# A change to a kernel

A Trainium2 kernel in raw Bass. Each change is traced through the code before it is run; then its result is given, and at the end why.

## The inputs

From the reference program:

~~~python
D_MODEL = 1024
BATCH = 1
SEQ = 256
DEPTH = 2
CHUNK = 64
Q_BLOCK = 128
ROPE_THETA = 10000.0
EPS = 1e-6
A_HEADS = 4
A_HEAD_DIM = 64
A_V_DIM = 2 * A_HEAD_DIM
B_HEADS = 8
B_KV_HEADS = 2
B_HEAD_DIM = 64
WINDOW = 128
WINDOW_CHUNKS = WINDOW // CHUNK
A_Q = A_HEADS * 2 * A_HEAD_DIM
A_K = A_HEADS * 2 * A_HEAD_DIM
A_V = A_HEADS * A_V_DIM
B_Q = B_HEADS * B_HEAD_DIM
B_K = B_KV_HEADS * B_HEAD_DIM
B_V = B_KV_HEADS * B_HEAD_DIM
L0_IN = A_Q + A_K + A_V + B_Q + B_K + B_V
L0_OUT = A_V + B_Q
L0_SPLIT = (A_Q, A_Q + A_K, A_Q + A_K + A_V, A_Q + A_K + A_V + B_Q,
            A_Q + A_K + A_V + B_Q + B_K)
C_HEADS = 16
C_Q_RANK = 256
C_KV_RANK = 128
C_NOPE = 64
C_ROPE = 32
C_V = 64
C_QK = C_NOPE + C_ROPE
C_IN = C_Q_RANK + C_KV_RANK + C_ROPE
C_OUT = C_HEADS * C_V
D_FF = 2816
N_EXPERTS = 8
TOP_K = 2
D_FF_EXPERT = 3584
kernel_name = "hybrid_diff_swa_mla_moe_trunk"
_drawn_inputs = setup_inputs
def setup_inputs(seed: int = 0) -> dict:
    key = jax.random.key(seed)
    ks = jax.random.split(key, 32)
    def w(k, shape, fan_in):
        return jax.random.normal(k, shape, jnp.float32) * fan_in ** -0.5
    def gain(k, n):
        return 1.0 + 0.05 * jax.random.normal(k, (n,), jnp.float32)
    return {
        "x": jax.random.normal(ks[0], (BATCH, SEQ, D_MODEL), jnp.float32),
        "l0_norm_attn": gain(ks[1], D_MODEL),
        "l0_w_in": w(ks[2], (D_MODEL, L0_IN), D_MODEL),
        "l0_a_q_norm": gain(ks[3], A_HEAD_DIM),
        "l0_a_k_norm": gain(ks[4], A_HEAD_DIM),
        "l0_a_lambda": 0.1 * jax.random.normal(ks[5], (4, A_HEAD_DIM), jnp.float32),
        "l0_a_subln": gain(ks[6], A_V_DIM),
        "l0_b_q_norm": gain(ks[7], B_HEAD_DIM),
        "l0_b_k_norm": gain(ks[8], B_HEAD_DIM),
        "l0_b_sinks": 0.5 * jax.random.normal(ks[9], (B_HEADS,), jnp.float32),
        "l0_w_out": w(ks[10], (L0_OUT, D_MODEL), L0_OUT),
        "l0_norm_ffn": gain(ks[11], D_MODEL),
        "l0_ffn_w_gu": w(ks[12], (D_MODEL, 2 * D_FF), D_MODEL),
        "l0_ffn_w_down": w(ks[13], (D_FF, D_MODEL), D_FF),
        "l1_norm_attn": gain(ks[14], D_MODEL),
        "l1_c_w_in": w(ks[15], (D_MODEL, C_IN), D_MODEL),
        "l1_c_q_lora_norm": gain(ks[16], C_Q_RANK),
        "l1_c_kv_lora_norm": gain(ks[17], C_KV_RANK),
        "l1_c_w_uq": w(ks[18], (C_Q_RANK, C_HEADS * C_QK), C_Q_RANK),
        "l1_c_w_ukv": w(ks[19], (C_KV_RANK, C_HEADS * (C_NOPE + C_V)), C_KV_RANK),
        "l1_c_q_norm": gain(ks[20], C_QK),
        "l1_c_k_norm": gain(ks[21], C_QK),
        "l1_c_w_out": w(ks[22], (C_OUT, D_MODEL), C_OUT),
        "l1_norm_ffn": gain(ks[23], D_MODEL),
        "l1_router": w(ks[24], (D_MODEL, N_EXPERTS), D_MODEL),
        "l1_exp_w_gu": w(ks[25], (N_EXPERTS, D_MODEL, 2 * D_FF_EXPERT), D_MODEL),
        "l1_exp_w_down": w(ks[26], (N_EXPERTS, D_FF_EXPERT, D_MODEL), D_FF_EXPERT),
    }
def setup_inputs(seed=0):
    import zlib
    import numpy as np
    out = dict(_drawn_inputs(seed))
    spreads = {}
    factors = {'l0_b_q_norm': 4.691,
     'l0_b_k_norm': 4.711,
     'l0_b_sinks': 8.0,
     'l1_c_q_lora_norm': 3.955,
     'l1_c_kv_lora_norm': 3.08,
     'l1_c_q_norm': 8.0,
     'l1_c_k_norm': 4.146}
    for name, (base, spread) in spreads.items():
        noise = np.random.default_rng([zlib.crc32(name.encode()), seed]).standard_normal(out[name].shape)
        drawn = base * np.exp(spread * noise) if base else spread * noise
        out[name] = __import__('jax').numpy.asarray(drawn.astype(out[name].dtype))
    for name, factor in factors.items():
        out[name] = (out[name] * factor).astype(out[name].dtype)
    return out
~~~

## The kernel

This version passes the check below. Parts that the changes do not touch are left out, as marked.

~~~python
import math
import numpy as np
import concourse.bass as bass
from concourse import mybir
from contextlib import ExitStack
P = 128
D = 1024
SEQ = 256
NT = SEQ // P
KC = D // P
CHUNK = 64
EPS = 1e-6
# ... lines 13 to 18 left out
C_HEADS, C_NOPE, C_ROPE, C_V = 16, 64, 32, 64
C_QK = C_NOPE + C_ROPE
# ... lines 21 to 45 left out
UQ = dense_pieces("w_uq", C_QR, C_HEADS * C_QK)
# ... lines 47 to 153 left out
def build(nc, A):
# ... lines 155 to 157 left out
    with ctx:
# ... lines 159 to 195 left out
        arena2 = sb("arena2", [P, 8192])
# ... lines 197 to 246 left out
        q1 = (hflat[:, 0:1536], arena3[:, 1024:2560])
        tab0 = tabs[:, 0:1024].rearrange("p (k t c d) -> p k t c d", k=4, t=NT, c=2)
        tab1 = tabs[:, 0:512].rearrange("p (k t c) -> p k t c", k=2, t=NT)
# ... lines 250 to 267 left out
        dve_step = sem("dve_step")
# ... lines 269 to 284 left out
        qk_normed = sem("qk_normed")
        qk_transposed = sem("qk_transposed")
# ... lines 287 to 289 left out
        qkT_copied = sem("qkT_copied")
# ... lines 291 to 295 left out
        q_squared = sem("q_squared")
# ... lines 297 to 403 left out
        def _(pool):
# ... lines 405 to 425 left out
            def build_tables(tab, g, half, lead, cos0):
                table = [rope[:, :, cos0 + j * half:cos0 + (j + 1) * half] for j in range(3)]
                for k in range(g.shape[1]):
# ... lines 429 to 432 left out
                    g0, g1 = g[:, k, lead:lead + half], g[:, k, lead + half:lead + 2 * half]
                    link(pool.tensor_tensor(c[:, :, lead:lead + half], bc(g0, 1, NT), table[0], ALU.mult))
                    link(pool.tensor_tensor(c[:, :, lead + half:lead + 2 * half], bc(g1, 1, NT), table[0], ALU.mult))
                    link(pool.tensor_tensor(s[:, :, half:2 * half], bc(g0, 1, NT), table[1], ALU.mult))
                    link(pool.tensor_tensor(s[:, :, 0:half], bc(g1, 1, NT), table[2], ALU.mult))
# ... lines 438 to 457 left out
            build_tables(lambda k: (tab1[:, k, :, 0:96], tab1[:, k, :, 96:128]), raw_gains1, 16, 64, 96)
# ... lines 459 to 461 left out
            half = C_ROPE // 2
            for t in range(NT):
# ... lines 464 to 466 left out
                cos, sin = tab1[:, 1, t, C_NOPE:C_QK], tab1[:, 1, t, 96:128]
                link(pool.tensor_tensor(tmp[:, 0:half], kr[:, half:], sin[:, 0:half], ALU.mult))
                link(pool.tensor_tensor(tmp[:, half:], kr[:, 0:half], sin[:, half:], ALU.mult))
                link(pool.tensor_tensor(out, kr, cos, ALU.mult))
                link(pool.tensor_tensor(out, out, tmp, ALU.add))
                pool.tensor_scalar(k_rope[:, t, 64:65], k_rope[:, t, 64:65], C_QK * EPS, None, ALU.add)\
# ... lines 473 to 489 left out
        def _(a):
# ... lines 491 to 687 left out
            for t in range(NT):
# ... lines 689 to 693 left out
                kb = k1[:, t, :].rearrange("p (s n) -> p s n", n=C_QK)
                o = R_OFF[R_LORA + t]
                for n in range(4):
                    src = bank(4 * t + n).rearrange("p (s n) -> p s n", n=C_NOPE + C_V)
                    a.activation(kb[:, 4 * n:4 * n + 4, 0:C_NOPE], src[:, :, 0:C_NOPE], ACT.Copy,
# ... lines 699 to 702 left out
                a.activation(k_sq.rearrange("p (s n) -> p s n", n=C_NOPE), kb[:, :, 0:C_NOPE], ACT.Square)\
# ... lines 704 to 706 left out
            def query_copies(t):
# ... lines 708 to 713 left out
                for n in range(3):
                    a.activation(q1[t][:, n * COLS:(n + 1) * COLS], bank(4 * t + n), ACT.Copy,
# ... lines 716 to 719 left out
                a.activation(q_sq, q1[t], ACT.Square).then_inc(q_squared, 1)
            def last_values():
                vb = v1[:, 1, :].rearrange("p (s n) -> p s n", n=C_V)
                o = R_OFF[R_LORA + 1]
                for n in range(4):
                    src = bank(4 + n).rearrange("p (s n) -> p s n", n=C_NOPE + C_V)
                    ins = a.activation(vb[:, 4 * n:4 * n + 4, :], src[:, :, C_NOPE:], ACT.Copy,
# ... lines 727 to 731 left out
            for t in range(NT):
                for q, dst in enumerate((kT1, qT1)):
                    for g in range(3):
                        if t == 0 and q == 1 and g == 2:
                            a.wait_ge(ms_ready, R_KQ1 + 2 * NT)
                        copy_heads(8 + 8 * t + 4 * q + g, dst[0:C_QK, 4 * g:4 * g + 4, t * P:(t + 1) * P],
                                   bank(4 * t + g)[0:C_QK, :].rearrange("p (s n) -> p s n", s=4))
# ... lines 739 to 845 left out
        def _(v):
# ... lines 847 to 890 left out
            def rotate(zt, nh, width, lead, half, cos, sin):
                s = zt.rearrange("p (s n) -> p s n", n=width)
                tmp = rope_tmp[:, 0:nh * 2 * half].rearrange("p (s n) -> p s n", n=2 * half)
                link(v.tensor_tensor(tmp[:, :, 0:half], s[:, :, lead + half:lead + 2 * half],
                                     bc(sin[:, 0:half], 1, nh), ALU.mult))
                link(v.tensor_tensor(tmp[:, :, half:2 * half], s[:, :, lead:lead + half],
                                     bc(sin[:, half:2 * half], 1, nh), ALU.mult))
                link(v.tensor_tensor(s, s, bc(cos, 1, nh), ALU.mult))
                return v.tensor_tensor(s[:, :, lead:], s[:, :, lead:], tmp, ALU.add)
# ... lines 900 to 1028 left out
            for i, (_, n, c0, c1, w) in enumerate(IN0):
                def task():
# ... lines 1031 to 1043 left out
                    for t in range(NT):
                        r = R_QK0 + 2 * q + t
                        link(rotate(chunk_heads(t, q), nh, HD, 0, HD // 2, tab0[:, tables[q], t, 0, :],
                                    tab0[:, tables[q], t, 1, :]))
                        v.wait_ge(rstd_ready, r + 1)
                        if q in (1, 3):
                            s = chunk_heads(t, q).rearrange("p (s n) -> p s n", n=HD)
                            v.tensor_tensor(s, s, bc(stat[:, R_OFF[r]:R_OFF[r] + nh], 2, HD), ALU.mult)\
                                .then_inc(qk_normed, 1)
# ... lines 1053 to 1091 left out
            for i, (name, k, c0, c1, w) in enumerate(FFN):
                def silus():
                    for t in range(NT):
                        silu_gate(k, t, w)
                        silu_up(k, t, w)
                def first_silus():
                    for t in range(NT):
                        silu_gate(k, t, w)
                    v.wait_ge(first_tile, F_UP)
                    silu_up(k, 0, w)
                    v.wait_ge(used, f0 + i + 1)
                    silu_up(k, 1, w)
                def split_act(kk, ww):
                    nj = ww // P
                    for t in range(NT):
                        s = (slice(None), slice(0, nj), slice(t * P, (t + 1) * P))
                        split_bank(X_FFN + 2 * kk + t, aT_lo[s], aT_hi[s],
                                   bank(2 + t)[:, 0:ww].rearrange("p (j n) -> p j n", j=nj))
                def acts():
                    split_act(k + 1, min(COLS, FF - (k + 1) * COLS))
                if name == "ffn_u" and c1 == KC and k:
                    after(f0 + i, silus)
                elif name == "ffn_u" and c1 == KC:
                    first_silus()
                    split_act(0, w)
                    split_ahead(f0 + i)
                elif name == "ffn_d" and transposes_act(k, c1):
                    after(f0 + i, acts)
                elif i + 1 < len(FFN):
                    after(f0 + i)
            def add_ffn(t, n):
                if t + n < 2:
                    v.wait_ge(first_tile, F_FFN + 2 * t + n)
                else:
                    v.wait_ge(used, f0 + len(FFN))
                add_residual(t, n, bank(4 + 2 * t + n))
            add_ffn(0, 0)
            add_ffn(0, 1)
            add_ffn(1, 0)
            split_half(X_NORM2, 0, 0, 0)
            split_half(X_NORM2 + 1, 0, 1, 1)
            add_ffn(1, 1)
            norm_mean(R_NORM2, 14, 0)
            split_half(X_NORM2 + 2, 1, 0, 2)
            split_half(X_NORM2 + 3, 1, 1, 3)
            norm_mean(R_NORM2, 14, 1)
            split_ahead(f0 + len(FFN) - 1)
            for t in range(NT):
                s = (slice(None), slice(0, 3), slice(t * P, (t + 1) * P))
                split_bank(X_LORA + t, hT_lo[s], hT_hi[s], bank(6 + t)[:, 0:3 * P].rearrange("p (c n) -> p c n", c=3))
                o = R_OFF[R_LORA + t]
                v.wait_ge(squared, 17 + t)
                link(v.tensor_scalar(stat[:, o:o + 1], stat[:, o:o + 1], 1.0 / C_QR, EPS, ALU.mult, ALU.add))
                v.tensor_scalar(stat[:, o + 1:o + 2], stat[:, o + 1:o + 2], 1.0 / C_KVR, EPS, ALU.mult, ALU.add)\
                    .then_inc(ms_ready, 1)
            for n in range(2):
                split_ahead(first(IN1) + n)
            v.wait_ge(tabs_built, 2)
            half = C_ROPE // 2
            def key_sums(t):
                r = R_KQ1 + t
                s = stat[:, R_OFF[r]:R_OFF[r] + C_HEADS]
                v.wait_ge(squared, 19 + t)
                v.wait_ge(key_rotated, t + 1)
                link(v.tensor_reduce(s, k_sq.rearrange("p (s n) -> p s n", n=C_NOPE), AX.X, ALU.add))
                v.tensor_scalar(s, s, k_rope[:, t, 64:65], 1.0 / C_QK, ALU.add, ALU.mult).then_inc(ms_ready, 1)
            def key_heads(t):
                r = R_KQ1 + t
                s = stat[:, R_OFF[r]:R_OFF[r] + C_HEADS]
                kb = k1[:, t, :].rearrange("p (s n) -> p s n", n=C_QK)
                v.wait_ge(rstd_ready, r + 1)
                v.tensor_tensor(kb[:, :, 0:C_NOPE], kb[:, :, 0:C_NOPE], bc(s, 2, C_NOPE), ALU.mult)
                v.tensor_tensor(kb[:, :, C_NOPE:], bc(k_rope[:, t, 0:C_ROPE], 1, C_HEADS), bc(s, 2, C_ROPE), ALU.mult)\
                    .then_inc(qk_normed, 1)
            def values(t):
                vb = v1[:, t, :].rearrange("p (s n) -> p s n", n=C_V)
                o = R_OFF[R_LORA + t]
                for n in range(4):
                    src = bank(4 * t + n).rearrange("p (s n) -> p s n", n=C_NOPE + C_V)
                    v.wait_ge(k_ready, 4 * t + n + 1)
                    ins = v.tensor_scalar(vb[:, 4 * n:4 * n + 4, :], src[:, :, C_NOPE:], stat[:, o + 1:o + 2], None,
                                          ALU.mult)
                ins.then_inc(v_copied, 1)
            def query_heads(t):
                r = R_KQ1 + NT + t
                v.wait_ge(q_squared, t + 1)
                link(v.tensor_reduce(stat[:, R_OFF[r]:R_OFF[r] + C_HEADS],
                                     q_sq.rearrange("p (s n) -> p s n", n=C_QK), AX.X, ALU.add))
                mean_square(r, 1.0 / C_QK)
                rotate(q1[t], C_HEADS, C_QK, C_NOPE, half, tab1[:, 0, t, 0:96], tab1[:, 0, t, 96:128])\
                    .then_inc(qk_normed, 1)
            def transposed_heads(t, q):
                g = 3
                copy_heads(8 + 8 * t + 4 * q + g, (kT1, qT1)[q][0:C_QK, 4 * g:4 * g + 4, t * P:(t + 1) * P],
                           bank(4 * t + g)[0:C_QK, :].rearrange("p (s n) -> p s n", s=4))
            for t in range(NT):
                v.wait_ge(rstd_ready, R_LORA + t + 1)
                if t == 0:
                    values(t)
                key_sums(t)
                if t == 0:
# ... lines 1193 to 1202 stand in the diff
                query_scale(t, 0, R_KQ1 + NT + t, C_HEADS, C_QK ** -0.5)
            transposed_heads(1, 1)
            attention(16, "C", [first(UQ) + i for i in range(len(UQ))])
            split_h(X_MERGE1)
            def copy_half(g):
                v.wait_ge(transposed, X_NORM3 + 2 * g + 2)
                v.tensor_copy(x_cols[:, 4 * g:4 * g + 4, P:2 * P], bank(2 + g).rearrange("p (c n) -> p c n", c=4))\
                    .then_inc(x_copied_odd, 1)
            residual(OUT1, F_OUT1, lambda: copy_half(0))
            norm_mean(R_NORM3, 20, 0)
            copy_half(1)
            L = rt[:, 32:48]
            Lt = L.rearrange("p (t e) -> p t e", t=NT)
            norm_mean(R_NORM3, 20, 1)
            v.wait_ge(routed, 1)
            v.tensor_copy(logits_T, bank(4)[:, 0:SEQ]).then_inc(logits_out, 1)
            v.wait_ge(moe_loaded, 64)
            v.wait_ge(tabs_built, 3)
            v.wait_ge(folded, 1)
            v.wait_ge(rstd_ready, R_NORM3 + NT)
            o = R_OFF[R_NORM3]
            link(v.tensor_tensor(Lt, bank(5)[:, 0:NT * NE].rearrange("p (t e) -> p t e", t=NT),
                                 bc(stat[:, o:o + NT], 2, NE), ALU.mult))
            link(v.tensor_reduce(rt[:, 48:50], Lt, AX.X, ALU.max))
            v.tensor_tensor(rt[:, 16:32].rearrange("p (t e) -> p t e", t=NT), Lt, bc(rt[:, 48:50], 2, NE),
                            ALU.subtract).then_inc(router_step, 1)
            gt = rt[:, 64:192].rearrange("p (t e f) -> p t e f", t=NT, e=NE)
            eq = rt[:, 256:384].rearrange("p (t e f) -> p t e f", t=NT, e=NE)
            sel = rt[:, 192:208]
            gates = rt[:, 208:224]
            mine, others = bc(Lt, 3, NE), bc(Lt, 2, NE)
            link(v.tensor_tensor(gt, others, mine, ALU.is_gt))
            link(v.tensor_tensor(eq, others, mine, ALU.is_equal))
            link(v.tensor_tensor(eq, eq, bc(tie, 1, NT), ALU.mult))
            link(v.tensor_tensor(gt, gt, eq, ALU.add))
            link(v.tensor_reduce(sel.rearrange("p (t e) -> p t e", t=NT), gt, AX.X, ALU.add))
            v.tensor_scalar(sel, sel, 1.5, None, ALU.is_lt).then_inc(ranks_ready, 1)
            v.wait_ge(ranks_ready, 1)
            v.wait_ge(logit_exp, 1)
            gates3 = gates.rearrange("p (t e) -> p t e", t=NT)
            link(v.tensor_tensor(gates, rt[:, 0:16], sel, ALU.mult))
            link(v.tensor_reduce(rt[:, 52:54], gates3, AX.X, ALU.add))
            link(v.reciprocal(rt[:, 54:56], rt[:, 52:54]))
            link(v.tensor_tensor(gates3, gates3, bc(rt[:, 54:56], 2, NE), ALU.mult))
            slot = rt[:, 224:240]
            v.wait_ge(counted, 1)
            link(v.scalar_tensor_tensor(out=slot, in0=bank(6)[:, 0:16], scalar=1.0, in1=sel, op0=ALU.add, op1=ALU.mult))
            link(v.tensor_scalar(slot, slot, -1.0, None, ALU.add))
            def add_scattered(n, b, e=None):
                v.wait_ge(scattered, per(n + 1, e, 4))
                xs = x[:, n % 2, n % 4 // 2 * COLS:(n % 4 // 2 + 1) * COLS]
                v.tensor_tensor(xs, xs, bank(b), ALU.add).then_inc(scat_added, 1)
            sorted_slot, sorted_gates = rt[:, 440:456], rt[:, 456:472]
            ranks, cnt, over, ids = rt[:, 472:479], rt[:, 480:488], rt[:, 488:496], rt[:, 496:504]
            def mark_slots(i0, i1):
                n = GROUP * GROUPS_AT[i0]
                for t in range(NT):
                    v.tensor_tensor(packed[:, t, SLOT0[i0]:SLOT0[i1]].rearrange("p (e s) -> p e s", s=n),
                                    bc(iota[:, 0:n], 1, i1 - i0),
                                    bc(sorted_slot[:, 8 * t + i0:8 * t + i1], 2, n), ALU.is_equal)\
                        .then_inc(onehot_ready, 1)
            def gate_slots(i0, i1):
                n = GROUP * GROUPS_AT[i0]
                for t in range(NT):
                    s = (slice(None), t, slice(SLOT0[i0], SLOT0[i1]))
                    v.tensor_tensor(packed_gated[s].rearrange("p (e s) -> p e s", s=n),
                                    packed[s].rearrange("p (e s) -> p e s", s=n),
                                    bc(sorted_gates[:, 8 * t + i0:8 * t + i1], 2, n), ALU.mult)\
                        .then_inc(onehot_ready, 1)
            def mark_slots_loop(p):
                for t in range(NT):
                    v.tensor_tensor(onehot[:, t, :, :], bc(iota[:, 0:CAP], 1, NE),
                                    bc(sorted_slot[:, 8 * t:8 * t + NE], 2, CAP), ALU.is_equal)\
                        .then_inc(onehot_ready, 1)
                v.wait_ge(onehot_ready, 2 * MARKS + 4 * (p - 1) + 2)
                for t in range(NT):
                    v.tensor_tensor(onehot_gated[:, t, :, :], onehot[:, t, 0:NE, :],
                                    bc(sorted_gates[:, 8 * t:8 * t + 8], 2, CAP), ALU.mult).then_inc(onehot_ready, 1)
            slot_te = slot.rearrange("p (t e) -> p t e", t=NT)
            sorted_te = sorted_slot.rearrange("p (t e) -> p t e", t=NT)
# ... lines 1283 to 1381 left out
        def _(pe):
# ... lines 1383 to 1427 left out
            def attention(s0, kind, between=None):
                def scores(i):
# ... lines 1430 to 1433 left out
                    for s in range(2):
                        p = 2 * (i % 4) + s
                        for m in range(2):
# ... lines 1437 to 1440 left out
                            else:
                                q = qT1[0:C_QK, 2 * p + m, t * P:(t + 1) * P]
                                kk = kT1[0:C_QK, 2 * p + m, 0:nk]
# ... lines 1444 to 1513 left out
            for t in range(NT):
                pe.wait_ge(qk_normed, 3 + t)
# ... lines 1516 to 1569 left out
                            ins = product(out, hT_hi[:, c, t * P:(t + 1) * P], hT_lo[:, c, t * P:(t + 1) * P],
                                          w_hi[:, s, o:o + w], w_lo[:, s, o:o + w], c == 0, c == KC - 1)
                    else:
                        if c0 == 0:
                            pe.wait_ge(lo_split, X_FFN + 2 * k + t + 1)
                        last = k == FFN_CHUNKS - 1
                        for n in range(2):
                            if last and t == 1 and n == 1:
                                for g in range(2):
                                    pe.wait_ge(x_updated, 5 + g)
                                    transpose_half(x, 0, g, g)
                            for j in range(c0, c1):
                                o = (j - c0) * D + n * COLS
                                ins = product(bank(4 + 2 * t + n), aT_hi[:, j, t * P:(t + 1) * P],
                                              aT_lo[:, j, t * P:(t + 1) * P], w_hi[:, s, o:o + COLS],
                                              w_lo[:, s, o:o + COLS], k == 0 and j == 0,
                                              last and j == w // P - 1)
                            if last and t + n < 2:
                                ins.then_inc(first_tile, 1)
                    if name == "ffn_u" and c1 == KC and k == 0 and t == 0:
                        ins.then_inc(first_tile, 1)
                ins.then_inc(used, 1)
                if name == "ffn_u" and c1 == KC and k == 0:
                    transpose_act(0, 0, w)
                if name == "ffn_d" and transposes_act(k, c1):
                    for t in range(NT):
                        transpose_act(k + 1, t, min(COLS, FF - (k + 1) * COLS))
            u = first(IN1)
            piece_wait(u)
            pe.wait_ge(lo_split, X_NORM2 + 1)
            piece_products(u, 0, bank(4)[:, 0:C_IN])
            for g in range(2):
                pe.wait_ge(x_updated, 7 + g)
                transpose_half(x, 1, g, 2 + g)
            piece_wait(u + 1)
            pe.wait_ge(lo_split, X_NORM2 + 2)
            piece_products(u + 1, 0, bank(4)[:, 0:C_IN]).then_inc(first_tile, 1)
            pe.wait_ge(lo_split, X_NORM2 + 3)
            piece_products(u, 1, bank(5)[:, 0:C_IN]).then_inc(used, 1)
            def transpose_lora(t):
                pe.wait_ge(evacuated, 11 + t)
                for c in range(3):
                    ins = pe.transpose(bank(6 + t)[:, c * P:(c + 1) * P], z1[:, t, c * P:(c + 1) * P], ident[:, :])
                ins.then_inc(transposed, 1)
            transpose_lora(0)
            pe.wait_ge(lo_split, X_NORM2 + 4)
            piece_products(u + 1, 1, bank(5)[:, 0:C_IN]).then_inc(used, 1)
            u = first(UKV)
            piece_wait(u)
            for t in range(NT):
                if t:
                    pe.wait_ge(lo_split, X_LORA + NT)
                else:
                    pe.wait_ge(lo_split, X_LORA + 1)
                for n in range(4):
                    if t == 0 and n == 2:
                        transpose_lora(1)
                    o = n * COLS
                    ins = product(bank(4 * t + n), hT_hi[:, 2, t * P:(t + 1) * P], hT_lo[:, 2, t * P:(t + 1) * P],
                                  w_hi[:, u % SLOTS, o:o + COLS], w_lo[:, u % SLOTS, o:o + COLS], True, True)
                ins.then_inc((first_tile, used)[t], 1)
            for t in range(NT):
                pe.wait_ge((v_copied, v_ready)[t], 1)
                for n in range(len(UQ)):
                    u = first(UQ) + n
                    piece_wait(u)
                    for c in range(C_QR // P):
                        o = c * COLS
                        ins = product(bank(4 * t + n), hT_hi[:, c, t * P:(t + 1) * P], hT_lo[:, c, t * P:(t + 1) * P],
                                      w_hi[:, u % SLOTS, o:o + COLS], w_lo[:, u % SLOTS, o:o + COLS],
                                      c == 0, c == C_QR // P - 1)
                    if t:
                        ins.then_inc(used, 1)
                    elif n == len(UQ) - 1:
                        ins.then_inc(first_tile, 1)
            def transpose_heads1(t, src):
                for g in range(4):
                    for j in range(4):
                        hd = 4 * g + j
                        ins = pe.transpose(bank(4 * t + g)[0:C_QK, j * P:(j + 1) * P],
# ... lines 1650 to 1659 stand in the diff
                    transpose_heads1(t, q1[t])
            def last_heads():
                transpose_heads1(1, q1[1])
                pe.wait_ge(qkT_ready, 16)
                pe.wait_ge(qkT_copied, 8)
            attention(16, "C", last_heads)
            transpose_h(lambda t: pe.wait_ge(merged, 3 + t))
            project(OUT1, out_bank, ready_merged(X_MERGE1), True, lambda: first_halves(9, (0, 2)))
            for t in range(NT):
                pe.wait_ge(x_updated, 11 + t)
                transpose_half(x, t, 1, 2 * t + 1)
            pe.wait_ge(x_copied, 2)
            pe.wait_ge(x_copied_odd, 2)
            for j in range(2):
                for q in range(4):
                    c = 2 * q + j
                    ins = pe.matmul(PS[GROUP * q:GROUP * (q + 1), 4, 0:SEQ], rw_gained[:, c, :], x_cols[:, c, :],
                                    start=j == 0, stop=j == 1)
            ins.then_inc(routed, 1)
            pe.wait_ge(logits_out, 1)
            pe.wait_ge(moe_loaded, 64)
            for t in range(NT):
                ins = pe.matmul(bank(5)[:, t * NE:(t + 1) * NE], logits_T[:, t * P:(t + 1) * P], fold,
                                start=True, stop=True)
            ins.then_inc(folded, 1)
            def token_clock(n):
                for _ in range(n):
                    pe.matmul(bank(3)[:, 0:SEQ], x_cols[:, 0, 0:P], x_cols[:, 0, :], start=True, stop=True)
            token_clock(6)
            pe.wait_ge(ranks_ready, 1)
            sel = rt[:, 192:208]
            pe.matmul(bank(6)[:, 0:8], triu, sel[:, 0:8], start=True, stop=True)
            pe.matmul(bank(6)[:, 8:16], ones, sel[:, 0:8], start=True, stop=False)
            pe.matmul(bank(6)[:, 8:16], triu, sel[:, 8:16], start=False, stop=True).then_inc(counted, 1)
            pe.matmul(bank(7)[:, 0:8], ones, sel[:, 0:8], start=True, stop=False)
            pe.matmul(bank(7)[:, 0:8], ones, sel[:, 8:16], start=False, stop=True).then_inc(counted, 1)
            def gather(i0):
                pe.wait_ge(h_ready, NT)
                i0, i1 = GATHERS[i0]
                n, banks = SLOT0[i1] - SLOT0[i0], gather_banks(i0, i1)
                per_bank = KC // len(banks)
                for q, b in enumerate(banks):
                    for c in range(per_bank):
                        for t in range(NT):
                            cc = per_bank * q + c
                            ins = pe.matmul(bank(b)[:, c * n:(c + 1) * n], h[:, t, cc * P:(cc + 1) * P],
                                            packed[:, t, SLOT0[i0]:SLOT0[i1]], start=t == 0, stop=t == NT - 1)
                    ins.then_inc(gathered, 1)
            def gather_loop(i):
                for b in range(2):
                    for c in range(4):
                        for t in range(NT):
                            cc = 4 * b + c
                            if isinstance(i, int):
                                oh = onehot[:, t, i, :]
                            else:
                                oh = onehot[:, t, bass.ds(i, 1), :].rearrange("p e n -> p (e n)")
                            ins = pe.matmul(bank(b)[:, c * CAP:(c + 1) * CAP], h[:, t, cc * P:(cc + 1) * P], oh,
                                            start=t == 0, stop=t == NT - 1)
                    ins.then_inc(gathered, 1)
            def scatter(weights, y, n, banks, halves=(0, 1)):
                for half in halves:
                    for t in range(NT):
                        pe.matmul(bank(banks[2 * half + t]), weights[0:n, t * P:(t + 1) * P],
                                  y[0:n, half * COLS:(half + 1) * COLS], start=True, stop=True).then_inc(scattered, 1)
            def scatter_block(b, banks, halves=(0, 1)):
                scatter(scatT_blocks[:, b, :], y_blocks[b % 2], BLOCK0[b + 1] - BLOCK0[b], banks, halves)
            def transpose_scatters():
                pe.wait_ge(onehot_ready, 2 * MARKS)
                for b in range(6):
                    s0, s1 = BLOCK0[b], BLOCK0[b + 1]
                    for t in range(NT):
                        o = 256 * (b % 2) + P * t
                        ins = pe.transpose(bank(3 + b // 2)[0:s1 - s0, o:o + P], packed_gated[:, t, s0:s1], ident[:, :])
                    if b % 2:
                        ins.then_inc(scat_transposed, 1)
            def transpose_scatters_loop(p):
                pe.wait_ge(onehot_ready, 2 * MARKS + 4 * p)
                for b in range(4):
                    for j in range(4):
# ... lines 1740 to 1845 left out
            for half in range(2):
                pe.wait_ge(y_ready, 2 * groups_before(1, 0) - (0 if half else GROUPS_AT[-1]))
                scatter_block(5, LAST_BANKS, (half,))
# ... lines 1849 to 1929 left out
~~~

## The check

Each version is built for the chip and then run in the instruction-level simulator with its race detector on. The run must end, and the outputs must be finite and agree with the reference within bounds. A version can fail by a data race, a semaphore race, a deadlock, NaN or inf, wrong values, a read of memory that it has not written, or a refusal by the build. The simulator fills memory that was never written with NaN and refuses most reads of bytes that still belong to an earlier tile. The race detector takes semaphore waits and drains, with what follows from them, as order. Queue order serves between TensorE's matmuls and transposes, except in the row-tile case below; on another engine it does not order a compute instruction's write after an earlier compute instruction's read, whatever the distance. It also counts as data races, when nothing orders them, two engines on one PSUM bank and 32-partition quadrant, reads included; two matmuls from different row tiles of one tiling mode into one bank and quadrant; and two Pool instructions in which different Q7 cores both read or both write the same 16 partitions, the cores being counted from each operand's start partition. A wait on an engine's compute instruction covers its earlier compute instructions. Most reads of SBUF or PSUM bytes last written under another tensor's name are refused, padding included.

## Change 1, to the kernel above

~~~diff
--- before.py
+++ after.py
@@ -1193,10 +1193,10 @@
                     split_ahead(first(UKV))
             key_heads(0)
             query_heads(0)
+            transposed_heads(0, 0)
             key_heads(1)
-            transposed_heads(0, 0)
+            transposed_heads(0, 1)
             query_heads(1)
-            transposed_heads(0, 1)
             transposed_heads(1, 0)
             for t in range(NT):
                 v.wait_ge(rstd_ready, R_KQ1 + NT + t + 1)
@@ -1650,10 +1650,10 @@
                                            src[:, hd * C_QK:(hd + 1) * C_QK], ident[:, :])
                     ins.then_inc(qk_transposed, 1)
             for t in range(NT):
-                pe.wait_ge(qk_normed, 5 + t)
+                pe.wait_ge(qk_normed, 5 + 2 * t)
                 pe.wait_ge(q_evac, 3 * t + 3)
                 transpose_heads1(t, k1[:, t, :])
-                pe.wait_ge(qk_normed, 7 + t)
+                pe.wait_ge(qk_normed, 6 + 2 * t)
                 pe.wait_ge(qkT_ready, 7 + 6 * t)
                 pe.wait_ge(qkT_copied, 5 + 2 * t)
                 if t == 0:
~~~

### Trace

1. The hunks.
Hunk 1 (Vector queue) moves `transposed_heads(0, 0)` ahead of `key_heads(1)` and `transposed_heads(0, 1)` ahead of `query_heads(1)`. It touches banks 3, kT1, qT1, k1, q_sq, `qk_transposed`, `qkT_copied`, `qk_normed` and `ms_ready`.
Hunk 2 (TensorE) changes two thresholds: k tiles wait for `qk_normed` 5 + 2t, and q tiles for 6 + 2t.

2. Do the new thresholds match the increments? Layer 0 increments `qk_normed` for q in (1, 3) and two tiles, which makes 4. The Vector order then gives `key_heads(0)` 5, `query_heads(0)` 6, `key_heads(1)` 7 and `query_heads(1)` 8. TensorE waits for 5 (k0), 6 (q0), 7 (k1) and 8 (q1), so each wait names its producer. All increments come from the Vector queue, so no other increment can meet a wait.

3. Can the early `transposed_heads(0, 0)` stall? It copies bank 3 into kT1 heads 12 to 15, with index 8 + 3 = 11. TensorE produces those transposes after `qk_normed` 5 and `q_evac` 3, and neither needs `key_heads(1)`. Both have what they need, so this copy goes through.

4. Can `transposed_heads(0, 1)` stall ahead of `query_heads(1)`? TensorE starts q0 after `qk_normed` 6, `qkT_ready` 7 (three ScalarE copies of k0 beyond layer 0's 4, as the numbers indicate) and `qkT_copied` 5 (the Vector copy of step 3). All four q0 groups are then transposed without any ScalarE copy of q0. ScalarE stops at `a.wait_ge(ms_ready, R_KQ1 + 2 * NT)` before group 2 of q0. The Vector copy does not depend on that group, so no cycle is seen in the printed lines.

5. What does that ScalarE wait protect? `R_KQ1 + 2 * NT` is R_KQ1 + 4. The increments past R_KQ1 come from `key_sums(0)`, `key_sums(1)`, `mean_square` in `query_heads(0)` and `mean_square` in `query_heads(1)`. The wait is therefore met once `query_heads(1)` has reduced q_sq. It stands only at `t == 0 and q == 1 and g == 2`, immediately before the first write to qT1 heads 8 to 11. Groups 0 and 1 are written without it. This is the shape of a guard for q_sq bytes lying under the upper part of qT1.

6. How far would that overlap reach? The definitions of q_sq and qT1 are left out, so the placement is inferred. q_sq holds C_HEADS * C_QK = 1536 columns. One group of qT1 is 4 heads * 256 = 1024 columns, so group 2 is columns 2048 to 3071 and group 3 is 3072 to 4095. A q_sq that begins at or after 2048, as unguarded groups 0 and 1 require, ends at 3584 or later and must enter group 3. `arena2` has 8192 columns, which is kT1 plus qT1 at 4096 each. Its last 1536 columns begin at qT1 column 2560, inside group 2, which fits the guard.

7. Who guards group 3 on the Vector queue? `transposed_heads(0, 1)` writes `qT1[0:C_QK, 12:16, 0:P]`, columns 3072 to 3199, 3328 to 3455 and so on, with no `ms_ready` wait printed. In the old order it followed `query_heads(1)`, whose `link(v.tensor_reduce(...q_sq...))` had completed. In the new order the copy comes first, and `query_heads(1)` then reads q_sq for tile 1.

8. Is anything between that copy and the reduce? `query_heads(1)` begins with `v.wait_ge(q_squared, 2)`, which is incremented by ScalarE's Square. That increment does not follow from the Vector copy, so it gives no completion order for it. The copy is signalled to TensorE, and the Vector queue does not wait for that signal. The Trainium skill states that the Vector engine's drain does not make a same-engine read after write safe without a semaphore. The copy's write and the reduce's read of the same q_sq columns are thus unordered. Even when ordered by chance, the sums for the upper heads of tile 1 would contain transposed q values.

9. The remaining moves: `key_heads(1)` writes k1 tile 1, while `transposed_heads(0, 0)` writes kT1 from bank 3. The earlier copy also precedes nothing that reads k_sq, because both `key_sums` calls ran before. This pair holds up.

10. Weighing: thresholds and waiting chains agree. The fault is the group 3 copy landing on q_sq before its tile 1 reduction. The unordered write and read is met first as a data race, with wrong values behind it. The uncertain part is the unseen placement and the body of `copy_heads`. The forecast is a data race.

Verdict before the run: it fails with a data race (chance of passing: 12 in 100).

### Result

The version failed with a data race.

~~~text
RaceCondition: Single-core race (core 0)
READ(arena2) without proper synchronization with prior op WRITE(arena2) which is DVE instruction #405, but this READ is only synchronized with DVE instructions through #402.
Prior Instruction I-8392 : DVE TensorCopy wait:S[qk_transposed]>=16 out=[dt.float32@arena2_set+3072:[[8192, 96], [256, 4], [1, 128]]] in=[dt.float32@PS_set+1536:[[4096, 96], [1, 512]]]  update:S[qkT_copied]++1
Current Instruction I-8394 : DVE TensorReduce wait:S[q_squared]>=2 out=[dt.float32@stat_set+118:[[136, 128], [1, 16]]] in=[dt.float32@arena2_set+2560:[[8192, 128], [96, 16], [1, 96]]] op=AluOpType.add axis=AxisListType.X  update:S[dve_step]++1
~~~

## Trying a fix

Steps 7 and 8 found this fault. WRITE #405, I-8392, is `transposed_heads(0, 1)` at arena2+3072; the READ, I-8394, is `query_heads(1)` reducing arena2+2560 to 4095, synchronized only through #402. The tile 1 sums must be read before the copy; a wait would only order destroyed data.

~~~diff
--- before.py
+++ after.py
@@ -1196,6 +1196,6 @@
             transposed_heads(0, 0)
             key_heads(1)
+            query_heads(1)
             transposed_heads(0, 1)
-            query_heads(1)
             transposed_heads(1, 0)
             for t in range(NT):
~~~

The reduce of `q_sq` is linked, so it completes before the copy overwrites those columns. The early `transposed_heads(0, 0)` and the new thresholds stay. TensorE needs `qk_normed` 6, 7 and 8 in its own order, and `query_heads(1)` needs no transpose of q0, so no printed cycle appears. The remaining risk is a left-out buffer overlap exposed by the earlier q0 transposes; `key_sums(1)` already precedes both, so it weighs little. Chance of passing: 91 in 100.

The patched version passed the check.

The pass confirms that restoring the reduce of `q_sq` ahead of `transposed_heads(0, 1)` removes the race, and the check found no other fault in the patched version, which was not run on a chip. It cures the fault, adds no wait, and keeps the early `transposed_heads(0, 0)` and both thresholds. It gives up the other move. That the copy would have met "destroyed data" assumes tile 1's Square comes before it, an order in left-out lines.

## Why change 1 failed

The deciding rule is the message's: a Vector read after a Vector write needs synchronization. The Trainium skill's Vector engine page agrees that the drain does not make a same-engine read after write safe. In the passing kernel the linked reduce of `query_heads(1)` stood ahead of the copy, and that protected `q_sq`. A chip would be harmed: even with an ordered copy, the reduce would sum transposed queries wherever the copy follows the Square (not run).

The trace in hindsight. Steps 7 and 8 decided it. Step 6 is partly false: "Its last 1536 columns begin at qT1 column 2560". The last 1536 columns of arena2 are 6656 to 8191; the message puts `q_sq` at 2560 to 4095, and `qT1` starts at arena2 column 0 since head 12 lies at 3072. Column 2560 of `qT1` was nonetheless right. Step 6 rested on left-out definitions, inferred from the `ms_ready` guard of step 5; the message settles the overlap. The wrong values named in step 8 were not seen in a run; the patched version reduces before the copy, so it lacks them.

To carry over. When a write moves ahead of a read on the same queue, check whether its destination shares bytes with that read's input; a wait guarding only the other engine's writes to the same tensor, as `ms_ready` does here, hints at such sharing.
